# A change to a kernel

A Trainium2 kernel in raw Bass. Each change is traced through the code before it is run; then its result is given, and at the end why.

## The inputs

From the reference program:

~~~python
D_MODEL = 1024
BATCH = 1
SEQ = 128
DEPTH = 2
DEC_BATCH = 1
DEC_SEQ = 128
PAST_LEN = 128
GRID_W = 64
GLA_HEADS = 4
GLA_DK = 64
GLA_DV = 128
GLA_KEY = GLA_HEADS * GLA_DK
GLA_VAL = GLA_HEADS * GLA_DV
GLA_GATE_RANK = 16
GLA_GATE_NORM = 16.0
GLA_CHUNK = 64
CONV_CH = 256
CONV_WIDTH = 31
NA_HEADS = 4
NA_HD = 64
NA_DIM = NA_HEADS * NA_HD
NA_WIN_ROWS = 8
NA_WIN_COLS = 16
NA_QBLOCK = 16
NA_KBLOCK = NA_QBLOCK + NA_WIN_COLS
MIX_WIDTH = GLA_VAL + CONV_CH + NA_DIM
IN_SPLITS = (GLA_KEY, GLA_KEY, GLA_VAL, GLA_VAL, 2 * GLA_GATE_RANK, 2 * CONV_CH, NA_DIM, NA_DIM, NA_DIM)
IN_WIDTH = 2 * GLA_KEY + 2 * GLA_VAL + 2 * GLA_GATE_RANK + 2 * CONV_CH + 3 * NA_DIM
N_EXPERTS = 64
TOP_K = 8
N_GROUPS = 8
TOPK_GROUPS = 4
EXPERT_DIM = 256
SHARED_DIM = 256
ROUTED_SCALE = 2.5
MOE_BLOCK = 128
EPS = 1e-6
kernel_name = 'hybrid_gla_conv_natten_moe_diffusion_step'
~~~

The reference program's inputs, by name, type and shape:

~~~text
x_prompt: float32 [1, 128, 1024]
x_sample: float32 [1, 128, 1024]
state_gla: float32 [1, 2, 2, 4, 64, 128]
cache_na_k: float32 [1, 2, 4, 128, 64]
cache_na_v: float32 [1, 2, 4, 128, 64]
c: float32 [1, 1024]
c_ctx: float32 [1024]
w_ada: float32 [2, 1024, 6144]
b_ada: float32 [2, 6144]
norm_mix: float32 [2, 1024]
norm_ffn: float32 [2, 1024]
w_in: float32 [2, 1024, 2848]
gla_w_gate: float32 [2, 2, 16, 256]
gla_b_gate: float32 [2, 2, 256]
gla_out_norm: float32 [2, 128]
conv_dw: float32 [2, 31, 256]
conv_dw_b: float32 [2, 256]
conv_ln_g: float32 [2, 256]
conv_ln_b: float32 [2, 256]
conv_pw: float32 [2, 256, 256]
na_q_norm: float32 [2, 64]
na_k_norm: float32 [2, 64]
na_rpb: float32 [2, 4, 15, 31]
w_out: float32 [2, 1024, 1024]
router_w: float32 [2, 1024, 64]
router_bias: float32 [2, 64]
exp_w_gate: float32 [2, 64, 1024, 256]
exp_w_up: float32 [2, 64, 1024, 256]
exp_w_down: float32 [2, 64, 256, 1024]
sh_w_gate: float32 [2, 1024, 256]
sh_w_up: float32 [2, 1024, 256]
sh_w_down: float32 [2, 256, 1024]
~~~

## The kernel

This version passes the check below. Parts that the changes do not touch are left out, as marked.

~~~python
import concourse.bass as bass
from concourse import mybir
F32 = mybir.dt.float32
BF16 = mybir.dt.bfloat16
I32 = mybir.dt.int32
U16 = mybir.dt.uint16
ALU = mybir.AluOpType
ACT = mybir.ActivationFunctionType
AX = mybir.AxisListType
P = 128
D = 1024
KT = D // P
DEPTH = 2
STREAMS = 2
HEADS = 4
DK = 64
# ... lines 17 to 22 stand in the diff
GRID_W = 64
WIN_ROWS = 8
WIN_COLS = 16
RPB_COLS = 2 * WIN_COLS - 1
RPB_HEAD = (2 * WIN_ROWS - 1) * RPB_COLS
# ... lines 28 to 32 left out
TOP_GROUPS = 4
FF = 256
# ... lines 35 to 40 stand in the diff
SLOT = 3 * KT * FF
EXPERT_SLOTS = (2, 3, 0, 4, 1)
SLOTS = len(EXPERT_SLOTS)
ADA_CHUNKS = 12
# ... lines 45 to 51 left out
def chunk_list(ada_chunks):
    chunks = [("in", I_CONV), ("in", I_NAX), ("ada", 0), ("in", I_QK), ("ada", 1), ("in", I_V), ("ada", 2), ("in", I_GG)]
    return chunks + [("ada", m) for m in range(3, ada_chunks)] + [("out", half) for half in range(OUT_CHUNKS)] + [("shared", 0)]
CHUNKS = [chunk_list(ada_chunks) for ada_chunks in ADA_MADE]
AT = [{chunk: n for n, chunk in enumerate(chunks)} for chunks in CHUNKS]
# ... lines 57 to 62 stand in the diff
UNITS_IN += [(I_V, 0, 512, False, st) for st in range(STREAMS)]
UNITS_IN += [(I_GG, 0, 512, False, st) for st in range(STREAMS)]
FIRST_QK = 9
LAST_UNIT = [max(u for u, unit in enumerate(UNITS_IN) if unit[0] == c) for c in range(len(IN_CHUNKS))]
# ... lines 67 to 70 left out
G2_BANKS = (0, 1, 3, 7)
G1_BANKS = (2, 3, 0, 1)
# ... lines 73 to 78 left out
WIDE = [sum(ws.count(w) for ws in WIDTHS) for w in range(5)]
def placed():
    at = {w: sum(WIDE[w + 1:]) for w in range(1, 5)}
    experts = []
    for ws in WIDTHS:
        first = 0
# ... lines 85 to 91 left out
LOADED = [(p, r) for p, experts in enumerate(PLACED) for r, first, w in experts]
EXPERT_PASS = [p for p, r in LOADED]
assert sorted(r for p, r in LOADED) == list(range(EXPERTS)) and all(sum(ws) == P // TILE for ws in WIDTHS)
LEFT_ROUNDS = 2
R_DW, R_DWB, R_LNG, R_LNB, R_ON, R_QN, R_KN, R_END = 0, 31, 32, 33, 34, 35, 36, 37
# ... lines 97 to 103 stand in the diff
    proj_done=17, proj_kept=17, z_shown=2, la_log=2, la_ready=2, conv_sig=2, tap=62, conv_ready=1,
# ... lines 105 to 111 stand in the diff
    sh_gu=2, sh_silu=2, sh_act=2, sh_turned=2, sh_kept=2, sh_done=2, G_ready=26, S_ready=26, X_shown=52,
    X_kept=52, gu_done=26, silu_done=26, act_done=26, turned=26, turn_kept=26, Y_shown=52, Y_kept=52,
# ... lines 114 to 116 left out
def rpb_window(rpb, layer, head, half):
    flat = rpb.rearrange("l h r c -> l (h r c)")
    first = head * RPB_HEAD + (WIN_ROWS - 2 + half) * RPB_COLS + (WIN_COLS - 1) - (GRID_W - 1)
# ... lines 120 to 124 left out
def build(nc, A):
    def sb(name, shape, dt=F32):
        return nc.alloc_sbuf_tensor(name, shape, dt)
# ... lines 128 to 131 left out
    current = [0]
    def past(name):
        return PER_LAYER[name] * current[0]
    ring = sb("ring", [P, RING, SLOT])
# ... lines 136 to 138 left out
    ada = store[:, 0:1536].rearrange("p (c n) -> p c n", c=ADA_CHUNKS)
# ... lines 140 to 144 left out
    hT = store[:, 3584:5632].rearrange("p (k n) -> p k n", k=KT)
# ... lines 146 to 152 left out
    v = mid[:, 1024:2048].rearrange("p (s n) -> p s n", s=STREAMS)
# ... lines 154 to 167 stand in the diff
    maskr = sb("maskr", [P, P])
    tri8 = sb("tri8", [P, GROUPS, GROUPS])
    cs = sb("cs", [P, KT, 32])
# ... lines 171 to 177 stand in the diff
    hpad = sb("hpad", [P, 2, STREAMS, P + 2 * HALO])
    gate = sb("gate", [P, STREAMS, EXPERTS])
    ones = sb("ones", [P, P])
    wanted = sb("wanted", [P, LEFT_ROUNDS * P])
# ... lines 182 to 203 left out
    kco = arena.take(HEADS * DK)
    att = p0.rearrange("p (b e) i -> p b e i", b=2)
    qd = p1[:, 2:4, :].rearrange("p b (r i) -> p b r i", r=2)
# ... lines 207 to 213 stand in the diff
    cTok = tm[:, 0:4, :].rearrange("p (s a) n -> p s (a n)", s=2)
    cSq = tm[:, 4:8, :].rearrange("p (s a) n -> p s (a n)", s=2)
    g2 = cat[:, :, :].rearrange("p k n -> p (k n)").rearrange("p (s n) -> p s n", s=2)
# ... lines 217 to 228 left out
    S = tmf[:, 384:640].rearrange("p (s n) -> p s n", s=STREAMS)
    g1 = [tmf[:, 0:512], tmf[:, 512:1024], hflat[:, 1024:1536], hflat[:, 1536:2048]]
# ... lines 231 to 235 left out
    top = naf[:, 384:512].rearrange("p (s g n) -> p s g n", s=2, n=8)
# ... lines 237 to 253 left out
    ps = nc.alloc_psum_tensor("ps", [P, 8, 512], F32)
    def bank(b, lo=0, hi=512):
        return ps[:, b, lo:hi]
    const_steps = [0]
    def step(ins):
        const_steps[0] += 1
        ins.then_inc(s["const_step"], 1)
    def steps_done(eng):
        eng.wait_ge(s["const_step"], const_steps[0])
    def keep(view, cond, fill, base, pattern, mult):
        step(nc.gpsimd.affine_select(out=view, in_=view, compare_op=cond, fill=fill, base=base,
                                     pattern=pattern, channel_multiplier=mult))
    def number(view, pattern, base=0, mult=0):
        step(nc.gpsimd.iota(view, pattern, base=base, channel_multiplier=mult,
                            allow_small_or_imprecise_dtypes=True))
# ... lines 269 to 275 stand in the diff
                last = nc.tensor.matmul(out[32 * c:32 * (c + 1), :], cs[:, kt, :], w[:, kt, P * c:P * (c + 1)],
                                        start=(kt == 0), stop=(kt == KT - 1))
# ... lines 278 to 280 left out
    def ada_columns(which, n):
        return A["w_ada"][which, :, 512 * n:512 * (n + 1)].rearrange("(p k) n -> p k n", k=KT)
    def load_bias(eng, which, lo, hi, sem):
        for c in range(4):
# ... lines 285 to 291 stand in the diff
    first_in = [s["first_in0"], s["first_in1"], s["first_in2"], s["first_in3"]]
    def dma_in(eng, out, in_, sem):
        eng.dma_start(out, in_).then_inc(sem, 16)
# ... lines 295 to 297 left out
        earlier = sum(pre_slot(m) == pre_slot(n) for m in range(n + 1))
# ... lines 299 to 322 left out
            eng.wait_ge(s["sh_done"], past("sh_done") + STREAMS)
# ... lines 324 to 330 stand in the diff
            sp.dma_start(craw[:, 0, 0, :], A["c_ctx"].rearrange("(p k) -> p k", k=KT)).then_inc(s["c_loaded"], 16)
            sp.dma_start(craw[:, 0, 1, :], A["c"][0].rearrange("(p k) -> p k", k=KT)).then_inc(s["c_loaded"], 16)
            for n in range(ADA_FIRST):
                sp.dma_start(ada_weights(n), ada_columns(0, n)).then_inc(first_in[n], 16)
                if n == 1:
                    for st, name in ((0, "x_prompt"), (1, "x_sample")):
                        sp.dma_start(x[:, st, :], A[name][0]).then_inc(s["x_loaded"], 16)
            for layer in range(DEPTH):
# ... lines 339 to 347 left out
                for n in range(PRE[layer]):
# ... lines 349 to 362 left out
                    elif kind == "in":
                        c0, cw = IN_CHUNKS[m]
                        dma_in(sp, slot[:, 0:KT * cw].rearrange("p (k n) -> p k n", k=KT),
                               A["w_in"][layer, :, c0:c0 + cw].rearrange("(k p) n -> p k n", p=P), sem)
                    elif kind == "out":
                        c0 = 512 * m
                        dma_in(sp, slot[:, 0:KT * 512].rearrange("p (k n) -> p k n", k=KT),
                               A["w_out"][layer, :, c0:c0 + 512].rearrange("(k p) n -> p k n", p=P), sem)
# ... lines 371 to 374 left out
                    if n == 1:
                        sp.wait_ge(s["const_set"], len(CONSTANTS))
# ... lines 377 to 380 left out
                        dma_in(sp, vec[R_ON:R_ON + 1, 0:DV], A["gla_out_norm"][layer:layer + 1, :], s["small_in"])
                        dma_in(sp, vec[R_ON:R_ON + 1, DV:2 * DV], A["gla_out_norm"][layer:layer + 1, :], s["small_in"])
                        for r, name in ((R_QN, "na_q_norm"), (R_KN, "na_k_norm")):
                            for j in range(CONV_CH // DK):
# ... lines 385 to 393 stand in the diff
                                       A["state_gla"][0, layer, dr, e::2].rearrange("h d v -> d h v"), s["small_in"])
                        dma_in(sp, wpw[:], A["conv_pw"][layer].rearrange("(c p) n -> p c n", p=P), s["small_in"])
                        dma_in(sp, wr[:], A["router_w"][layer].rearrange("(k p) n -> p k n", p=P), s["small_in"])
                        dma_in(sp, rbias[:], A["router_bias"][layer:layer + 1, :].partition_broadcast(P)[:, 0, :], s["small_in"])
                    if n == PRE_SLOTS:
# ... lines 399 to 402 left out
                        for half in range(2):
                            for hh in range(HEADS):
                                sp.dma_start(
                                    biasr[64 * half:64 * (half + 1), hh, :].rearrange("p (r k) -> p r k", k=GRID_W),
                                    rpb_window(A["na_rpb"], layer, hh, half)).then_inc(s["attn_in"], 16)
# ... lines 408 to 411 left out
                def gate_up_free(k):
# ... lines 413 to 417 left out
                    elif slot == 3:
                        sp.wait_ge(s["st_kept"], past("st_kept") + 1)
                        sp.wait_ge(s["go_ready"], past("go_ready") + STREAMS)
# ... lines 421 to 446 left out
            sp.dma_start(A["y_prompt"][0], x[:, 0, :]).then_inc(s["y_out"], 16)
            sp.dma_start(A["y_sample"][0], x[:, 1, :]).then_inc(s["y_out"], 16)
# ... lines 449 to 457 left out
        def numbers(k, part):
            at, n = ((0, 2), (20, 16), (10, 2), (100, 4), (120, 4), (140, 2))[k]
# ... lines 460 to 469 left out
        def decayed(eng, tt, g):
            st, a, dr = g // 4, g // 2 % 2, g % 2
# ... lines 472 to 474 left out
            q_, k_ = (t[:, a, P * st:P * (st + 1)] for t in (qT, kT))
# ... lines 476 to 486 stand in the diff
        @block.tensor
        def _(pe):
# ... lines 489 to 495 left out
            pe.wait_ge(s["const_set"], len(CONSTANTS))
# ... lines 497 to 505 stand in the diff
                        pe.wait_ge(s["norm_in"], past("norm_in") + 48)
                        nc.tensor.transpose(bank(b, 32, 32 + 2 * KT), gains, ident[0:2 * KT, 0:2 * KT])
                    for i, n in enumerate((6 * k + 2, 6 * k + 3, 6 * k, 6 * k + 1)):
                        last = mm(bank(b, 8 * i, 8 * (i + 1)), ada[:, n, :], pick[:, :, :, 0], start=True, stop=(k == 1))
# ... lines 510 to 521 left out
                def ada_step(m):
# ... lines 523 to 527 left out
                    ada_product(ada_weights(pre_slot(AT[current[0]]["ada", m])), ada_bank(m)).then_inc(s["ada_done"], 1)
# ... lines 529 to 540 left out
                def project(c, units=None):
                    mine = [u for u, unit in enumerate(UNITS_IN) if unit[0] == c]
                    for u in mine if units is None else mine[units]:
# ... lines 544 to 546 left out
                            pe.wait_ge(s["proj_kept"], past("proj_kept") + u - len(PROJ_BANKS) + 1)
                        c0, w, by_channel, st = UNITS_IN[u][1:]
# ... lines 549 to 555 stand in the diff
                            else:
                                last = mm(bank(b, 0, w), hT[:, kt, P * st:P * (st + 1)], wt[:, kt, :],
                                          start=(kt == 0), stop=(kt == KT - 1))
                        last.then_inc(s["proj_done"], 1)
                project(I_CONV, slice(0, 4))
                pe.wait_ge(s["small_in"], past("small_in") + 16 * N_SMALL)
                pe.wait_ge(s["vec_in"], past("vec_in") + 16 * N_VEC)
# ... lines 563 to 568 left out
                for st2 in range(STREAMS):
                    mm(bank(st2), lrT[:, P * st2:P * (st2 + 1)], wg[:], start=True, stop=True).then_inc(s["z_shown"], 1)
# ... lines 571 to 576 left out
                for st in range(STREAMS):
                    for c in range(2):
                        at = 256 * st + P * c
# ... lines 580 to 582 left out
                pe.wait_ge(s["attn_in"], past("attn_in") + 16 * N_ATTN)
                for b, c0 in ((2, 0), (3, 256)):
                    for a in range(PAIRS):
                        for st in range(STREAMS):
                            at = 256 * a + P * st
# ... lines 588 to 594 left out
                for c in range(2):
                    for st in range(STREAMS):
                        at = 256 * c + P * st
# ... lines 598 to 625 left out
                blocks = [(p0[:, i, :]) for i in range(HEADS)]
# ... lines 627 to 631 left out
                def decays(g):
                    st, a, dr = g // 4, g // 2 % 2, g % 2
                    if g:
# ... lines 635 to 642 stand in the diff
                    pe.wait_ge(s["X_ready"], past("X_ready") + g + 1)
                    if g:
                        pe.wait_ge(s["masked"], past("masked") + g)
                    for lv in range(LEVELS + (dr == 0)):
# ... lines 647 to 656 left out
                def outputs(g):
# ... lines 658 to 663 left out
                    pe.wait_ge(s["masked"], past("masked") + g + 1)
                    for e in range(2):
# ... lines 666 to 671 left out
                        last.then_inc(s["o_shown"], 1)
                pe.wait_ge(s["matrices"], 1)
# ... lines 674 to 712 left out
                pe.wait_ge(s["masked"], past("masked") + 8)
# ... lines 714 to 728 left out
                for st in range(STREAMS):
                    pe.wait_ge(s["go_ready"], past("go_ready") + st + 1)
                    for hh in range(HEADS):
# ... lines 732 to 745 stand in the diff
                def logits(st):
                    pe.wait_ge(s["hT_ready"], past("hT_ready") + 2 * STREAMS + 2 * (st + 1))
                    for kt in range(KT):
                        last = mm(bank(2 + 4 * st, 0, EXPERTS), hT[:, kt, P * st:P * (st + 1)], wr[:, kt, :],
                                  start=(kt == 0), stop=(kt == KT - 1))
                    last.then_inc(s["logits_shown"], 1)
                def turn_back(st):
# ... lines 753 to 755 left out
                    last.then_inc(s["h_shown"], 1)
                pe.wait_ge(s["g1_kept"], past("g1_kept") + 4)
# ... lines 758 to 763 left out
                turn_back(1)
# ... lines 765 to 771 stand in the diff
                    for kt in tiles:
                        last = mm(bank(4 + st), hT[:, kt, P * st:P * (st + 1)], gate_up(shared, kt),
                                  start=(kt == 0), stop=(kt == KT - 1))
# ... lines 775 to 787 left out
                pe.wait_ge(s["h_copied"], past("h_copied") + STREAMS)
# ... lines 789 to 813 left out
                def tiles(p):
                    k0 = EXPERT_PASS.index(p)
# ... lines 816 to 926 left out
        def _(act):
            act.wait_ge(s["c_loaded"], 32)
            nc.scalar.activation(craw[:, 1], craw[:, 0], ACT.Sigmoid).then_inc(s["c_sig"], 1)
            def first_kept(n):
                act.wait_ge(s["first_done"], n + 1)
                nc.scalar.copy(ada[:, n, :], bank(FIRST_BANKS[n], 0, P)).then_inc(s["first_kept"], 1)
# ... lines 933 to 935 left out
            act.wait_ge(s["const_set"], len(CONSTANTS))
# ... lines 937 to 941 left out
            for layer in range(DEPTH):
                current[0] = layer
                def two(b):
                    return ps[:, b:b + 2, :].rearrange("p b n -> p (b n)")
# ... lines 946 to 957 left out
                def keep_ada(m):
                    act.wait_ge(s["ada_done"], past("ada_done") + m + 1)
                    nc.scalar.copy(ada[:, (ADA_FIRST + m) % ADA_CHUNKS, :], ada_bank(m)).then_inc(s["ada_kept"], 1)
# ... lines 961 to 965 left out
                def kept(u):
                    c, c0, w, by_channel, st = UNITS_IN[u]
                    act.wait_ge(s["proj_done"], past("proj_done") + u + 1)
# ... lines 969 to 975 stand in the diff
                        last = nc.scalar.mul(qT[:, u - FIRST_QK, :], wide, float(DK) ** -0.5)
                    elif c == I_QK:
                        last = nc.scalar.copy(kT[:, u - FIRST_QK - 2, :], wide)
# ... lines 979 to 1008 left out
                nc.scalar.copy(kcT, bank(1, 0, 256).rearrange("p (a n) -> p a n", a=2)).then_inc(s["nT_ready"], 1)
# ... lines 1010 to 1016 left out
                      .then_inc(s["conv_neg"], 1)
# ... lines 1018 to 1023 stand in the diff
                        for a in range(PAIRS):
# ... lines 1025 to 1033 left out
                nc.scalar.copy(cat[:, 4:6, :], bank(4).rearrange("p (o n) -> p o n", o=2)).then_inc(s["cat_conv"], 1)
                kept(LAST_UNIT[I_GG])
                act.wait_ge(s["pT_shown"], past("pT_shown") + 1)
                nc.scalar.copy(pT, ps[:, 1:4, :].rearrange("p b (i n) -> p (b i) n", n=P)).then_inc(s["pT_ready"], 1)
                keep_ada(3)
                for g in range(8):
                    act.wait_ge(s["decay_shown"], past("decay_shown") + g + 1)
                    if g == 1:
# ... lines 1042 to 1048 stand in the diff
                    elif 2 <= g < 2 + ADA_MADE[layer] - ADA_GLA:
                        keep_ada(ADA_GLA - 2 + g)
                    if g == 1:
                        act.wait_ge(s["pv_shown"], past("pv_shown") + 1)
                        nc.scalar.copy(cat[:, 6:8, :], bank(2).rearrange("p (a n) -> p a n", a=2)).then_inc(s["cat_na"], 1)
# ... lines 1054 to 1059 left out
                nc.scalar.activation(kd.rearrange("p a n -> p (a n)"), bank(1), ACT.Exp).then_inc(s["st_exp"], 1)
                act.wait_ge(s["st_shown"], past("st_shown") + 1)
                act.wait_ge(s["X_ready"], past("X_ready") + 8)
                nc.scalar.copy(hflat[0:DK, 0:1024], ps[0:DK, 0:2, :].rearrange("p b n -> p (b n)")).then_inc(s["st_kept"], 1)
                for st in range(STREAMS):
                    act.wait_ge(s["goT_shown"], past("goT_shown") + st + 1)
                    nc.scalar.mul(cat[:, 0:4, P * st:P * (st + 1)], bank(st).rearrange("p (k n) -> p k n", n=P),
# ... lines 1067 to 1074 stand in the diff
                    nc.scalar.activation(g1[u], x[:, st, 512 * half:512 * (half + 1)], ACT.Square,
                                         accum_out=half_ss[:, u:u + 1]).then_inc(s["square_done"], 1)
# ... lines 1077 to 1087 left out
                def copy_h(st):
                    act.wait_ge(s["h_shown"], past("h_shown") + st + 1)
# ... lines 1090 to 1092 left out
                    last.then_inc(s["h_copied"], 1)
# ... lines 1094 to 1098 left out
                act.wait_ge(s["h_copied"], past("h_copied") + 1)
                split_h(0, 0).then_inc(s["hs1"], 1)
                copy_h(1)
                act.wait_ge(s["h_copied"], past("h_copied") + 2)
                split_h(0, 1).then_inc(s["hs1"], 1)
                for st in range(STREAMS):
# ... lines 1105 to 1113 stand in the diff
                for st in range(STREAMS):
                    act.wait_ge(s["rest2"], past("rest2") + st + 1)
# ... lines 1116 to 1124 left out
                for st in range(STREAMS):
                    act.wait_ge(s["sh_turned"], past("sh_turned") + st + 1)
                    nc.scalar.copy(sh_actT[:, st, :], bank(4 + st, 0, FF)).then_inc(s["sh_kept"], 1)
# ... lines 1128 to 1131 left out
                for p in range(PASSES):
# ... lines 1133 to 1136 left out
                    nc.scalar.copy(turn, bank(5)).then_inc(s["turn_kept"], 1)
# ... lines 1138 to 1144 left out
                with act.If(left_any > 0):
                    with act.Fori(0, EXPERTS) as k:
                        tokens = act.value_load(left_i[0:1, bass.ds(k, 1)], min_val=0, max_val=STREAMS * P)
                        for r in range(LEFT_ROUNDS):
                            m = k * LEFT_ROUNDS + r + 1
                            with act.If(tokens > P * r):
# ... lines 1151 to 1163 left out
                                nc.scalar.copy(turn, bank(5)).then_inc(s["left_kept"], 1)
# ... lines 1165 to 1172 left out
        def _(dve):
# ... lines 1174 to 1184 left out
            for layer in range(DEPTH):
                current[0] = layer
                tt, ts, stt = nc.vector.tensor_tensor, nc.vector.tensor_scalar, nc.vector.scalar_tensor_tensor
                def two(b):
                    return ps[:, b:b + 2, :].rearrange("p b n -> p (b n)")
# ... lines 1190 to 1198 left out
                def diagonal(st, r):
                    ts(diag[:, st, :], ident[:], r, None, ALU.mult).then_inc(s["diag_ready"], 1)
                def keep_hT(k, st):
                    dve.wait_ge(s["hT_shown"], past("hT_shown") + 2 * (STREAMS * k + st) + 2)
                    dve.wait_ge(s["mod_ready"], past("mod_ready") + k + 1)
                    for kt in range(KT // 2, KT):
                        at = P * (kt - KT // 2)
# ... lines 1206 to 1208 left out
                if layer == 0:
                    dve.wait_ge(s["x_loaded"], 32)
                    dve.wait_ge(s["const_set"], len(CONSTANTS))
# ... lines 1212 to 1231 left out
                for t in range(TAPS):
                    for c in range(2):
                        k = 2 * t + c
                        shifted = hpad[:, c, :, t:t + P]
                        wt = vecT[:, c, R_DW + t:R_DW + t + 1]
# ... lines 1237 to 1282 left out
                def combine(g):
                    st, a, dr = g // 4, g // 2 % 2, g % 2
                    dve.wait_ge(s["pair_shown"], past("pair_shown") + 2 * g + 2)
                    if st == 1 and dr == 0:
                        dve.wait_ge(s["o_shown"], past("o_shown") + 2 * (a + 1))
                    def shown(lv):
                        at = P * (lv % 4)
# ... lines 1290 to 1303 left out
                    last.then_inc(s["masked"], 1)
                    dve.wait_ge(s["masked"], past("masked") + g + 1)
# ... lines 1306 to 1308 left out
                dve.wait_ge(s["matrices"], 1)
                for g in range(8):
                    combine(g)
                for st in range(STREAMS):
# ... lines 1313 to 1317 left out
                    dve.wait_ge(s["o_shown"], past("o_shown") + 4 * (st + 1))
# ... lines 1319 to 1327 left out
                    tt(g4, g4, t4, ALU.mult).then_inc(s["go_ready"], 1)
                def mixed(st, half):
                    u = 2 * st + half
                    dve.wait_ge(s["g1_kept"], past("g1_kept") + u + 1)
# ... lines 1332 to 1334 left out
                    tt(xs, xs, g1[u], ALU.add).then_inc(s["x_mid"], 1)
# ... lines 1336 to 1385 left out
                def rest(part, kept, left):
                    for st in range(STREAMS):
                        dve.wait_ge(s[kept], past(kept) + st + 1)
                        tt(h_by_k[:, st], h_by_k[:, st], hs[:, part, st], ALU.subtract).then_inc(s[left], 1)
# ... lines 1390 to 1406 left out
                nc.vector.tensor_copy(order_i, ps[0:EXPERTS, 2, 256:256 + EXPERTS]).then_inc(s["order_ready"], 1)
# ... lines 1408 to 1492 left out
                for st in range(STREAMS):
# ... lines 1494 to 1498 left out
                    tt(x[:, st, :], x[:, st, :], tmflat, ALU.add).then_inc(s["x_done"], 1)
                    dve.wait_ge(s["x_done"], STREAMS * layer + st + 1)
        @block.gpsimd
        def _(pool):
            number(wanted[:], [[1, LEFT_ROUNDS * P]])
            number(expert_no[:], [[0, EXPERTS]], mult=1)
            pool.wait_ge(s["const_set"], len(CONSTANTS))
            keep(ident[:], ALU.not_equal, 1.0, 0, [[-1, P]], 1)
            keep(flip[:], ALU.not_equal, 1.0, -(P - 1), [[1, P]], 1)
# ... lines 1508 to 1515 stand in the diff
            rows = [maskr[64 * half:64 * half + 64, :].rearrange("p (r k) -> p r k", k=GRID_W) for half in range(2)]
            for half in range(2):
                steps_done(pool)
                keep(rows[half][:, :, 0:48], ALU.is_ge, NEVER, -(GRID_W - 1 - 8), [[0, 2], [1, 48]], 1)
# ... lines 1520 to 1526 left out
            for half in range(2):
                steps_done(pool)
                keep(rows[half][:, :, 16:64], ALU.is_ge, NEVER, GRID_W - 1 + 7 - 16, [[0, 2], [-1, 48]], -1)
            steps_done(pool)
            pool.sem_inc(s["built"], 1)
            for layer in range(DEPTH):
                current[0] = layer
                if layer == 0:
                    for lv in range(LEVELS):
                        w = P >> (lv + 1)
                        nb = P // (2 * w)
                        early, late = halves(lv)
                        blocks = [[-2 * w, nb], [0, w]]
                        keep(late[0], ALU.is_ge, 0.0, -w, blocks, 1)
                        keep(early[0], ALU.is_ge, 0.0, -1, [[-2 * w, nb], [-1, w]], 1)
                        keep(early[1], ALU.is_ge, 0.0, 0, [[-2 * w, nb], [-1, w]], 1)
                        keep(late[1], ALU.is_ge, 0.0, -w, blocks, 1)
                        keep(late[2], ALU.is_ge, 0.0, 0, blocks, 1)
                        step(nc.gpsimd.memset(early[2], 0.0))
                        keep(early[3], ALU.is_ge, 0.0, -w, blocks, 1)
                        step(nc.gpsimd.memset(late[3], 0.0))
                    steps_done(pool)
                    for lv in range(LEVELS):
                        w = P >> (lv + 1)
                        nb = P // (2 * w)
                        early, late = halves(lv)
                        blocks_up = [[2 * w, nb], [0, w]]
                        tok_up = [[2 * w, nb], [1, w]]
                        keep(late[0], ALU.is_ge, 0.0, w, tok_up, -1)
                        keep(early[0], ALU.is_ge, 0.0, w - 1, blocks_up, -1)
                        keep(early[1], ALU.is_ge, 0.0, w - 1, blocks_up, -1)
# ... lines 1558 to 1563 stand in the diff
                nc.gpsimd.tensor_tensor(biasr, biasr, maskr[:].unsqueeze(1).broadcast_to([P, HEADS, P]), ALU.add)\
                  .then_inc(s["bias_ready"], 1)
                pool.wait_ge(s["small_in"], past("small_in") + 16 * N_SMALL)
                pool.wait_ge(s["nq_ready"], past("nq_ready") + 1)
                nc.gpsimd.tensor_tensor(kco.rearrange("p (h d) -> p h d", h=HEADS),
                                        nq[:, 0, 256:512].rearrange("p (h d) -> p h d", h=HEADS),
                                        gk[:].unsqueeze(1).broadcast_to([P, HEADS, DK]), ALU.mult).then_inc(s["kco_ready"], 1)
# ... lines 1571 to 1608 left out
~~~

## The check

Each version is built for the chip and then run in the instruction-level simulator with its race detector on. The run must end, and the outputs must be finite and agree with the reference within bounds. A version can fail by a data race, a semaphore race, a deadlock, NaN or inf, wrong values, a read of memory that it has not written, or a refusal by the build. The simulator fills memory that was never written with NaN and refuses most reads of bytes that still belong to an earlier tile.

## Change 1, to the kernel above

~~~diff
--- before.py
+++ after.py
@@ -17,6 +17,8 @@
 DV = 128
 PAIRS = HEADS // 2
 RANK = 16
+LR_TILES = ((0, 3), (3, 6), (6, 8))
+LR_BIAS = 2 * RANK * len(LR_TILES)
 CONV_CH = 256
 TAPS = 31
 HALO = TAPS // 2
@@ -35,6 +37,7 @@
 ROUTED_SCALE = 2.5
 EPS = 1e-6
 LEVELS = 7
+HALF = P // 2
 NEVER = -1e30
 RSQRT_SEED = float(0x5F3759DF)
 RING = 4
@@ -57,6 +60,7 @@
 PRE = [len(chunks) for chunks in CHUNKS]
 ADA_IN = 3
 ADA_GLA = 5
+I_LR = 0
 UNITS_IN = [(I_CONV, 0, 2 * RANK, True, None)] + [(I_CONV, 2 * RANK + P * j, P, True, None) for j in range(4)]
 UNITS_IN += [(I_NAX, c0, w, False, st) for st in range(STREAMS) for c0, w in ((0, 512), (512, 256))]
 UNITS_IN += [(I_QK, P * j, P, True, None) for j in range(4)]
@@ -97,7 +101,7 @@
 LASTING = """left_clear stored const_step x_loaded c_sig c_step y_out c_loaded const_set first_in0 first_in1 first_in2 first_in3
 first_done first_kept matrices built x_done act_step dve_step""".split()
 PER_LAYER = dict(
-    chunk_in0=16 * 7, chunk_in1=16 * 6, chunk_in2=16 * 6, small_in=288, vec_in=128, norm_in=48, attn_in=160,
+    chunk_in0=16 * 7, chunk_in1=16 * 6, chunk_in2=16 * 6, small_in=352, vec_in=128, norm_in=48, attn_in=160,
     shared_in=48, gate_in0=416, gate_in1=384, gate_in2=416, gate_in3=416, gate_in4=416, down_in0=208,
     down_in1=192, down_in2=208, down_in3=208, down_in4=208, ada_done=12, ada_kept=12, bias_in=64,
     square_done=5, mod_shown=2, mod_ready=2, diag_ready=4, hT_shown=8, hT_ready=8, vec_shown=1, vec_ready=1,
@@ -105,7 +109,7 @@
     convT_shown=1, ctok_ready=1, convB_shown=1, conv_neg=2, cact_ready=1, pw_shown=1, cat_conv=1, nq_ready=1,
     kco_ready=1, nT_shown=1, nT_ready=1, bias_ready=1, scores_shown=2, max_ready=2, p_exp=2, p_ready=1,
     pT_shown=1, pT_ready=1, pv_shown=1, cat_na=1, decay_shown=8, E_ready=8, X_ready=8, pair_shown=16,
-    masked=8, o_shown=8, go_ready=2, goT_shown=2, g1_shown=4, g1_kept=4, h_shown=2, h_copied=2,
+    masked=8, o_shown=8, go_ready=2, goT_shown=2, g1_shown=2, g1_kept=4, h_shown=2, h_copied=2,
     cat_gla=2, st_pre=1, st_exp=1, kd_ready=1, st_shown=1, st_kept=1, mix_shown=4, x_mid=4, logits_shown=2,
     scored=2, g2_shown=1, g2_kept=1, hs1=2, hs2=2, hs3=2, ordered=1, tables_shown=1, tables_kept=1,
     order_shown=1, sorted_shown=1, order_ready=1, rest1=2, rest2=2, chosen_ready=1, counted=1, places=1,
@@ -154,14 +158,15 @@
     gg = mid[:, 2048:3072].rearrange("p (s n) -> p s n", s=STREAMS)
     la = mid[:, 3072:4096].rearrange("p (s a n) -> p s a n", s=STREAMS, a=2)
     ci = mid[:, 4096:5120].rearrange("p (a n) -> p a n", a=4)
-    lrT = sb("lrT", [33, STREAMS * P])
+    lrT = sb("lrT", [LR_BIAS + 1, STREAMS * P])
     cat = sb("cat", [P, KT, STREAMS * P])
     sm = sb("sm", [P, 256])
     ident = sb("ident", [P, P])
     flip = sb("flip", [P, P])
     pick = sb("pick", [P, 4, STREAMS, P])
-    mf = sb("mf", [P, LEVELS + 1, P])
-    mb = sb("mb", [P, LEVELS + 1, P])
+    mf = sb("mf", [P, LEVELS, HALF])
+    mb = sb("mb", [P, LEVELS, HALF])
+    mall = sb("mall", [P, 2, P])
     suf = sb("suf", [P, 2, P])
     maskf = sb("maskf", [P, LEVELS + 1, P], BF16)
     maskb = sb("maskb", [P, LEVELS, P], BF16)
@@ -171,7 +176,7 @@
     craw = sb("craw", [P, 3, 2, KT])
     vec = sb("vec", [R_END, CONV_CH])
     vecT = sb("vecT", [P, 2, R_END])
-    wg = sb("wg", [33, 2 * HEADS * DK])
+    wg = sb("wg", [LR_BIAS + 1, 2 * HEADS * DK])
     s0 = sb("s0", [P, 2, HEADS, DV])
     gk = sb("gk", [P, DK])
     rbias = sb("rbias", [P, EXPERTS])
@@ -207,7 +212,9 @@
     assert arena.at <= SLOT
     sq = h[:, :, :].rearrange("p s n -> p (s n)")[:, 0:1024].rearrange("p (s n) -> p s n", s=2)
     nq = h[:, :, :].rearrange("p s n -> p (s n)")[:, 1024:2048].rearrange("p (s n) -> p s n", s=2)
-    E = h[:, :, :].rearrange("p s (l n) -> p s l n", n=P)
+    mf_wide, mb_wide = (ring[:, 3, at:at + LEVELS * P].rearrange("p (l n) -> p l n", n=P)
+                        for at in (4 * 1024, 4 * 1024 + LEVELS * P))
+    E = h[:, :, :].rearrange("p s (b l n) -> p s b l n", b=2, n=HALF)
     X = hT[:, :, :].rearrange("p k n -> p (k n)").rearrange("p (b l n) -> p b l n", b=2, n=P)
     tm = sb("tm", [P, LEVELS + 1, P])
     hflat = h[:, :, :].rearrange("p s n -> p (s n)")
@@ -269,7 +276,7 @@
     def halves(lv):
         w = P >> (lv + 1)
         return ([t[:, lv, :].rearrange("p (b a r) -> p b a r", a=2, r=w)[:, :, a, :]
-                 for t in (mf, mb, maskf, maskb)] for a in range(2))
+                 for t in (mf_wide, mb_wide, maskf, maskb)] for a in range(2))
     def ada_product(w, out):
         for kt in range(KT):
             for c in range(4):
@@ -285,7 +292,7 @@
             eng.dma_start(ada[32 * c + 2:32 * c + 3, lo:hi, :],
                           A["b_ada"][which:which + 1, :].rearrange("l (n c m) -> l n c m", c=4, m=P)[:, lo:hi, c, :])\
                .then_inc(sem, 16)
-    CONSTANTS = ((cs, 0.0), (ident, 0.0), (flip, 0.0), (pick, 0.0), (mf, 1.0), (mb, 1.0), (suf, 1.0), (maskf, 1.0),
+    CONSTANTS = ((cs, 0.0), (ident, 0.0), (flip, 0.0), (pick, 0.0), (mf_wide, 1.0), (mb_wide, 1.0), (mall, 1.0), (suf, 1.0), (maskf, 1.0),
                  (maskb, 1.0), (maskr, 0.0), (tri8, 1.0), (s0, 0.0), (wg, 0.0), (lrT, 1.0), (hpad, 0.0),
                  (ones, 1.0)) + tuple(
                      (caps[:, sum(WIDE[w + 1:]):sum(WIDE[w:])], float(TILE * w)) for w in range(1, 5) if WIDE[w])
@@ -324,7 +331,7 @@
     chunk_in = [s["chunk_in0"], s["chunk_in1"], s["chunk_in2"]]
     gate_in = [s["gate_in0"], s["gate_in1"], s["gate_in2"], s["gate_in3"], s["gate_in4"]]
     down_in = [s["down_in0"], s["down_in1"], s["down_in2"], s["down_in3"], s["down_in4"]]
-    N_SMALL, N_VEC, N_ATTN = 18, 8, 2 * HEADS + 2
+    N_SMALL, N_VEC, N_ATTN = 22, 8, 2 * HEADS + 2
     with nc.Block() as block:
         @block.sync
         def _(sp):
@@ -385,9 +392,10 @@
                                 dma_in(sp, vec[r:r + 1, DK * j:DK * (j + 1)], A[name][layer:layer + 1, :], s["vec_in"])
                         dma_in(sp, gk[:], A["na_k_norm"][layer:layer + 1, :].partition_broadcast(P)[:, 0, :], s["small_in"])
                         for dr in range(2):
-                            dma_in(sp, wg[RANK * dr:RANK * (dr + 1), 256 * dr:256 * (dr + 1)],
-                                   A["gla_w_gate"][layer, dr], s["small_in"])
-                            dma_in(sp, wg[32:33, 256 * dr:256 * (dr + 1)],
+                            for j in range(len(LR_TILES)):
+                                at = 2 * RANK * j + RANK * dr
+                                dma_in(sp, wg[at:at + RANK, 256 * dr:256 * (dr + 1)], A["gla_w_gate"][layer, dr], s["small_in"])
+                            dma_in(sp, wg[LR_BIAS:LR_BIAS + 1, 256 * dr:256 * (dr + 1)],
                                    A["gla_b_gate"][layer, dr:dr + 1, :], s["small_in"])
                             for e in range(2):
                                 dma_in(sp, s0[DK * e:DK * (e + 1), dr, e::2, :],
@@ -476,11 +484,17 @@
             for lv in range(LEVELS):
                 w = P >> (lv + 1)
                 for part, src in ((0, (k_, q_)[dr]), (1, (q_, k_)[dr])):
-                    views = [t.rearrange("p (b a r) -> p b a r", a=2, r=w)[:, :, part, :]
-                             for t in (X[:, dr, lv, :], E[:, dr, lv, :], src)]
+                    if lv == 0:
+                        views = [X[:, dr, 0, w * part:w * (part + 1)], E[:, dr, part, 0, :], src[:, w * part:w * (part + 1)]]
+                    else:
+                        views = [t.rearrange("p (h b a r) -> p h b a r", h=2, a=2, r=w)[:, :, :, part, :]
+                                 for t in (X[:, dr, lv, :], src)]
+                        decay = E[:, dr, :, lv, :].rearrange("p h (b a r) -> p h b a r", a=2, r=w)[:, :, :, part, :]
+                        views = [views[0], decay, views[1]]
                     last = tt(*views, ALU.mult)
             if st == 1:
-                last = tt(qd[:, a, dr, :], E[:, dr, LEVELS, :], q_, ALU.mult)
+                last = tt(qd[:, a, dr, :].rearrange("p (h n) -> p h n", h=2), E[:, dr, :, LEVELS, :],
+                          q_.rearrange("p (h n) -> p h n", h=2), ALU.mult)
             last.then_inc(s["X_ready"], 1)
         def ada_bank(m):
             return bank(0 if m < ADA_IN else 5 if m == ADA_IN else 3, 0, P)
@@ -497,9 +511,13 @@
             for layer in range(DEPTH):
                 current[0] = layer
                 mm = nc.tensor.matmul
-                def show(n, st, b):
-                    for c in range(4):
-                        last = mm(bank(b, P * c, P * (c + 1)), pick[:, c, st, :], ada[:, n, :], start=True, stop=True)
+                def show_g1(st):
+                    for c in range(2):
+                        for half in range(2):
+                            for tile in range(2):
+                                at, r = 256 * half + P * c, slice(HALF * tile, HALF * (tile + 1))
+                                last = mm(bank(G1_BANKS[2 * st + tile], at, at + P), pick[r, 2 * tile + c, st, :],
+                                          ada[r, 4 + half, :], start=True, stop=True)
                     return last
                 def modulation(k, b):
                     if k == 0:
@@ -549,7 +567,13 @@
                         cw = IN_CHUNKS[c][1]
                         wt = ring[:, pre_slot(AT[current[0]]["in", c]), 0:KT * cw].rearrange("p (k n) -> p k n", k=KT)[:, :, c0:c0 + w]
                         b = PROJ_BANKS[u % len(PROJ_BANKS)]
-                        for kt in range(KT):
+                        if u == I_LR:
+                            for i in range(LR_TILES[0][1]):
+                                for j, (k0, k1) in enumerate(LR_TILES):
+                                    if k0 + i < k1:
+                                        last = mm(ps[w * j:w * (j + 1), b, 0:STREAMS * P], wt[:, k0 + i, :], hT[:, k0 + i, :],
+                                                  start=(i == 0), stop=(k0 + i == k1 - 1))
+                        for kt in range(0 if u == I_LR else KT):
                             if by_channel:
                                 last = mm(ps[0:w, b, 0:STREAMS * P], wt[:, kt, :], hT[:, kt, :],
                                           start=(kt == 0), stop=(kt == KT - 1))
@@ -635,8 +659,13 @@
                         pe.wait_ge(s["E_ready"], past("E_ready") + g)
                     m = (mf, mb)[dr]
                     for b in range(2):
-                        last = mm(bank(b), la[:, st, dr, P * a:P * (a + 1)],
-                                  m[:, 4 * b:4 * (b + 1), :].rearrange("p l n -> p (l n)"), start=True, stop=True)
+                        r = slice(HALF * b, HALF * (b + 1))
+                        last = mm(bank(b, 0, LEVELS * HALF), la[r, st, dr, P * a:P * (a + 1)],
+                                  m[r, :, :].rearrange("p l n -> p (l n)"), start=True, stop=True)
+                    if st == 1:
+                        for b in range(2):
+                            last = mm(bank(b, LEVELS * HALF, 512), la[:, st, dr, P * a:P * (a + 1)],
+                                      mall[:, dr, HALF * b:HALF * (b + 1)], start=True, stop=True)
                     last.then_inc(s["decay_shown"], 1)
                 def pairs(g):
                     st, a, dr = g // 4, g // 2 % 2, g % 2
@@ -732,14 +761,12 @@
                         last = nc.tensor.transpose(bank(st, P * hh, P * (hh + 1)), gg[:, st, P * hh:P * (hh + 1)], ident[:])
                     last.then_inc(s["goT_shown"], 1)
                 pe.wait_ge(s["bias_in"], past("bias_in") + 64)
-                for st in range(STREAMS):
-                    for half in range(2):
-                        if st == 1:
-                            pe.wait_ge(s["cat_gla"], past("cat_gla") + half + 1)
-                        show(4 + half, st, G1_BANKS[2 * st + half]).then_inc(s["g1_shown"], 1)
+                show_g1(0).then_inc(s["g1_shown"], 1)
+                pe.wait_ge(s["cat_gla"], past("cat_gla") + STREAMS)
+                show_g1(1).then_inc(s["g1_shown"], 1)
                 for half in range(2):
                     mix(half, 0, range(HEADS)).then_inc(s["mix_shown"], 1)
-                pe.wait_ge(s["g1_kept"], past("g1_kept") + 1)
+                pe.wait_ge(s["g1_kept"], past("g1_kept") + 2)
                 modulation(1, G1_BANKS[0])
                 for half in range(2):
                     mix(half, 1, range(HEADS)).then_inc(s["mix_shown"], 1)
@@ -765,7 +792,10 @@
                 pe.wait_ge(s["h_copied"], past("h_copied") + 1)
                 for st in range(STREAMS):
                     for half in range(2):
-                        last = show(10 + half, st, G2_BANKS[2 * st + half])
+                        for c in range(4):
+                            at, r = P * (2 * st + half), slice(32 * c, 32 * (c + 1))
+                            last = mm(bank(G2_BANKS[c], at, at + P), pick[r, c, st, :], ada[r, 10 + half, :],
+                                      start=True, stop=True)
                 last.then_inc(s["g2_shown"], 1)
                 shared = pre_slot(AT[current[0]]["shared", 0])
                 def shared_gate_up(st, tiles):
@@ -969,7 +999,7 @@
                     b = PROJ_BANKS[u % len(PROJ_BANKS)]
                     wide = bank(b, 0, STREAMS * P)
                     if u == 0:
-                        last = nc.scalar.copy(lrT[0:2 * RANK, :], ps[0:2 * RANK, b, 0:STREAMS * P])
+                        last = nc.scalar.copy(lrT[0:LR_BIAS, :], ps[0:LR_BIAS, b, 0:STREAMS * P])
                     elif c == I_CONV:
                         last = nc.scalar.copy(ci[:, u - 1, :], wide)
                     elif c == I_QK and u < FIRST_QK + 2:
@@ -1018,6 +1048,7 @@
                 act.wait_ge(s["conv_neg"], past("conv_neg") + 2)
                 nc.scalar.activation(csig, cacc[:].rearrange("p c s t -> p c (s t)"), ACT.Sigmoid)\
                   .then_inc(s["conv_sig"], 1)
+                act.wait_ge(s["matrices"], 1)
                 for st in range(STREAMS):
                     act.wait_ge(s["max_ready"], past("max_ready") + st + 1)
                     for e in range(2):
@@ -1042,7 +1073,9 @@
                         act.wait_ge(s["kco_ready"], past("kco_ready") + 1)
                     if g >= 2:
                         act.wait_ge(s["X_ready"], past("X_ready") + g - 1)
-                    nc.scalar.activation(E[:, g % 2, :, :], two(0).rearrange("p (l n) -> p l n", n=P), ACT.Exp)\
+                    levels = LEVELS + g // 4
+                    nc.scalar.activation(E[:, g % 2, :, 0:levels, :],
+                                         ps[:, 0:2, 0:HALF * levels].rearrange("p b (l n) -> p b l n", n=HALF), ACT.Exp)\
                       .then_inc(s["E_ready"], 1)
                     if g == 0:
                         keep_ada(ADA_GLA - 1)
@@ -1067,8 +1100,11 @@
                                   vecT[:, 0, R_ON:R_ON + 1]).then_inc(s["cat_gla"], 1)
                 act.wait_ge(s["go_ready"], past("go_ready") + STREAMS)
                 for u in range(4):
-                    act.wait_ge(s["g1_shown"], past("g1_shown") + u + 1)
-                    nc.scalar.copy(g1[u], bank(G1_BANKS[u])).then_inc(s["g1_kept"], 1)
+                    st, half = u // 2, u % 2
+                    act.wait_ge(s["g1_shown"], past("g1_shown") + st + 1)
+                    first = G1_BANKS[2 * st]
+                    nc.scalar.copy(g1[u].rearrange("p (b n) -> p b n", b=2),
+                                   ps[:, first:first + 2, 256 * half:256 * (half + 1)]).then_inc(s["g1_kept"], 1)
                 def squares(st, half):
                     act.wait_ge(s["x_mid"], past("x_mid") + 2 * st + half + 1)
                     u = 2 * st + half
@@ -1105,9 +1141,9 @@
                     act.wait_ge(s["rest1"], past("rest1") + st + 1)
                     split_h(1, st).then_inc(s["hs2"], 1)
                 act.wait_ge(s["g2_shown"], past("g2_shown") + 1)
-                for st in range(STREAMS):
-                    for half in range(2):
-                        last = nc.scalar.copy(g2[:, st, 512 * half:512 * (half + 1)], bank(G2_BANKS[2 * st + half]))
+                for c in range(4):
+                    last = nc.scalar.copy(g2[:, :, :].rearrange("p s (h c n) -> p (s h) c n", h=2, n=P)[:, :, c, :],
+                                          bank(G2_BANKS[c]).rearrange("p (u n) -> p u n", n=P))
                 last.then_inc(s["g2_kept"], 1)
                 act.wait_ge(s["tables_shown"], past("tables_shown") + 1)
                 nc.scalar.copy(tables, ps[0:EXPERTS, 6, :].rearrange("p (a n) -> p a n", a=4)).then_inc(s["tables_kept"], 1)
@@ -1508,8 +1544,8 @@
             for c in range(4):
                 for st in range(STREAMS):
                     keep(pick[:, c, st, :], ALU.not_equal, 1.0, -(32 * c + st), [[0, P]], 1)
-            keep(mf[:, LEVELS, :], ALU.is_ge, 0.0, 0, [[1, P]], -1)
-            keep(mb[:, LEVELS, :], ALU.is_ge, 0.0, 0, [[-1, P]], 1)
+            keep(mall[:, 0, :], ALU.is_ge, 0.0, 0, [[1, P]], -1)
+            keep(mall[:, 1, :], ALU.is_ge, 0.0, 0, [[-1, P]], 1)
             keep(suf[:, 0, :], ALU.is_ge, 0.0, -1, [[-1, P]], 1)
             keep(suf[:, 1, :], ALU.is_ge, 0.0, -1, [[1, P]], -1)
             step(nc.gpsimd.memset(maskf[:, LEVELS, :], 0.0))
@@ -1558,6 +1594,9 @@
                         keep(late[1], ALU.is_ge, 0.0, w - 1, tok_up, -1)
                         keep(late[2], ALU.is_ge, 0.0, w - 1, blocks_up, -1)
                         keep(early[3], ALU.is_ge, 0.0, 2 * w - 1, blocks_up, -1)
+                    steps_done(pool)
+                    for whole, halved in ((mf_wide, mf), (mb_wide, mb)):
+                        step(nc.gpsimd.tensor_tensor(halved[:], whole[:, :, 0:HALF], whole[:, :, HALF:P], ALU.add))
                     steps_done(pool)
                     pool.sem_inc(s["matrices"], 1)
                 pool.wait_ge(s["attn_in"], past("attn_in") + 16 * N_ATTN)
~~~

### Trace

1. Hunks in order.
- Constants `LR_TILES`, `LR_BIAS` = 96, `HALF` = 64, `I_LR` = 0.
- `small_in` 288 to 352, `g1_shown` 4 to 2 per layer.
- `lrT`, `wg` grow to 97 rows. `mf`, `mb` become [128,7,64]; `mall` [128,2,128] is new.
- `mf_wide`, `mb_wide` are views of `ring[:, 3, 4096:5888]`. `E` becomes [p,s,b,l,64].
- `halves` and `CONSTANTS` use the wide masks; `N_SMALL` 22; gate weights are loaded three times.
- `decayed` reads `E` by halves. `show` gives way to `show_g1` and 32-row products for g2.
- The first projection unit is split over three column tiles; `decays` uses 64-row products; ACT copies for `lrT`, `E`, g1 and g2 follow.
- ACT gains a wait on `matrices`; Pool folds the wide masks.

2. Does the `small_in` count balance? Per `dr` the loads were one weight, one bias and two states, so 8 of 18. They are now 3+1+2, so 12, and 10+12 = 22. 22*16 = 352 agrees with the table.

3. Is the split projection the same sum? `w` is 32. At i=0 the products are kt 0, 3, 6 into partitions 0, 32, 64 with `start`. At i=1 they are 1, 4, 7, where 7 stops tile 2. At i=2 they are 2 and 5 with `stop`; 8 fails `k0 + i < k1`. All eight tiles occur once. The groups lie open in one bank, but the Trainium skill's PSUM page says a start clears bits only on the quadrants written and that different column tiles may use one bank. Each group has its own quadrant. The loop `range(0 if u == I_LR else KT)` then runs zero times, and `last` is kt 5, the last issued; matmuls complete in order per the TensorE page. ACT copies rows 0 to 95, all written.

4. Does the gate product rebuild the gate? `wg` rows 32j+16dr hold the same weight for j = 0, 1, 2, row 96 the bias, and the rest 0.0 from `(wg, 0.0)`. `lrT` row 96 stays 1.0 from `(lrT, 1.0)`, since ACT writes only `lrT[0:LR_BIAS, :]`. Contraction over 97 rows adds the three partial sums times one weight, plus bias. The sum is right.

5. Do the folded masks lose information? Level 0, w=64: `early[0]` keeps t > n and, from the `w - 1` keep, t <= 63; `late[0]` keeps t >= 64 and t <= n. Columns of a half therefore use tokens of that half only. `early[1]` and `late[1]` have the same bounds, t in 0..63 and t >= 64. At level 1, w=32, blocks are 64 wide; at level 6, w=1, 2 wide; none crosses 64. So in `whole[:, :, 0:HALF]` + `whole[:, :, HALF:P]` one addend is zero on each row. A product over rows 64b..64b+63 gives the decays of half b.

6. The inclusive prefix (old level 7) does cross halves. It moved to `mall`, kept with the same condition and multiplied over all 128 rows into columns 448:512 of bank b. It runs only for `st == 1`, the only printed reader being `qd` under `if st == 1`. For g=0 ACT takes `levels` 7, so 448 columns, all written; for g=4 and g=7 it takes 8, so 512. No unwritten column is read.

7. Can the row tiles collide in PSUM? Rows 0..63 go to bank 0 and rows 64..127 to bank 1, so the two different row tiles have separate banks. The later `mall` product spans all rows and shares the array rows of the earlier one in that bank; its `start` clears bits, not data, and nothing accumulates afterwards. The skill's collision case is two different row tiles of one tiling mode, which this is not.

8. Layout of `E`: h has 1024 per s, which is 2*8*64. ACT writes [p,2,levels,64] from `ps[:, 0:2, 0:HALF * levels]`; element (b,l,n) matches. In `decayed` level 0 takes `E[:, dr, part, 0, :]`, with part equal to half. At level 1, b=1, and at level 6, b=32, r=1: operands have at most three free dimensions, which the three 3-D patterns of the skill's scalar-operand page hold. g%2 = dr, so the slot matches.

9. g1: for c', the row 32c'+st with c' = 2*tile+c lies in rows 64*tile..+63. The product lands in bank `G1_BANKS[2 * st + tile]` at 256*half+128c. ACT joins banks `first`, `first+1`: (2,3) then (0,1), adjacent. `g1[u]` gets chunks 0,1 then 2,3 of that half. Each row tile owns a bank.

10. g1 waits. Stream 1 overwrites banks 0 and 1, where `goT` stood; `cat_gla` + 2 precedes both. `modulation(1, G1_BANKS[0])` overwrites bank 2, now read by u=0 and u=1; the wait rose to `g1_kept` + 2, which covers both. Increments are 2 a layer, and ACT waits for st+1: 1,1,2,2. The count agrees.

11. g2: chunk c is in rows 32c..32c+31 and goes alone to `G2_BANKS[c]` at 128*(2st+half). The copy takes `(s h)` with strides 1024 and 512, mergeable, so u = 2s+h. Each bank has one row tile, and the four banks are the ones used before.

12. New Pool instructions: `steps_done(pool)` precedes the folds, so all keeps are complete; another precedes `sem_inc(matrices)`. Pool reads and writes SBUF only. `pe.wait_ge(s["matrices"], 1)` stands before the decays, so `mf` and `mall` are complete when read.

13. Do the wide masks share bytes with a live buffer? 4096+2*896 = 5888 <= 6144. A 512-column ada load takes 8*512 = 4096 elements, so a first load in that slot would end exactly where the masks begin. Later tenants of slot 3 are attention scratch, whose offsets are left out. The softmax writes on ACT now follow `act.wait_ge(s["matrices"], 1)`; `kco` is written by Pool after the folds; expert weights in slot 3 wait for `st_kept` and `go_ready`. The earlier `kcT` copy and the `biasr` load have unprinted addresses, so no overlap follows from printed lines.

14. Does the added ACT wait deadlock? Before `matrices` Pool waits only for `const_set` and its own steps, as far as the lines show. No cycle appears. SBUF use falls: `mf` and `mb` held 2048 floats, and with `mall` now hold 1152.

15. No printed line yields a fault. The riskiest new access is the masks' borrowed place in ring slot 3, closed for the softmax writes by the new `matrices` wait; the rest depends on unprinted scratch offsets. The forecast is that the version passes, with a data race on slot 3 as the main alternative.

Verdict before the run: it passes the check (chance of passing: 80 in 100).

### Result

The version passed the check. It also gave the right result on a Trainium2 chip.

## Why change 1 passed

A near version failed with a data race:

~~~text
RaceCondition: Serialization hazard (Pool instruction with Q7 core 0 reading SBUF partitions 64-79 then Pool instruction with Q7 core 4 reading SBUF partitions 64-79): the earlier instruction is Pool instruction #40 and engine Pool is only synchronized with Pool instructions through #36 when the current instruction issues; two Q7 cores both reading, or both writing, the same 16 SBUF partitions at the same time can corrupt data and hang the Pool engine (seen on trn2 hardware). Make the Pool engine wait for the earlier instruction's completion before it issues the current one.
Earlier instruction:
[cut]
~~~

From that version to this one (the hunks that bear on the fault; one other is left out):

~~~diff
--- before.py
+++ after.py
@@ -213,4 +213,6 @@
     sq = h[:, :, :].rearrange("p s n -> p (s n)")[:, 0:1024].rearrange("p (s n) -> p s n", s=2)
     nq = h[:, :, :].rearrange("p s n -> p (s n)")[:, 1024:2048].rearrange("p (s n) -> p s n", s=2)
+    mf_wide, mb_wide = (ring[:, 3, at:at + LEVELS * P].rearrange("p (l n) -> p l n", n=P)
+                        for at in (4 * 1024, 4 * 1024 + LEVELS * P))
     E = h[:, :, :].rearrange("p s (b l n) -> p s b l n", b=2, n=HALF)
     X = hT[:, :, :].rearrange("p k n -> p (k n)").rearrange("p (b l n) -> p b l n", b=2, n=P)
@@ -275,9 +277,5 @@
         w = P >> (lv + 1)
         return ([t[:, lv, :].rearrange("p (b a r) -> p b a r", a=2, r=w)[:, :, a, :]
-                 for t in (maskf, maskb)] for a in range(2))
-    def half_blocks(t, half, lv):
-        w = P >> (lv + 1)
-        return (t[HALF * half:HALF * (half + 1), lv, :].rearrange("p (b a r) -> p b a r", a=2, r=w)[:, :, a, :]
-                for a in range(2))
+                 for t in (mf_wide, mb_wide, maskf, maskb)] for a in range(2))
     def ada_product(w, out):
         for kt in range(KT):
@@ -1051,4 +1049,5 @@
                 nc.scalar.activation(csig, cacc[:].rearrange("p c s t -> p c (s t)"), ACT.Sigmoid)\
                   .then_inc(s["conv_sig"], 1)
+                act.wait_ge(s["matrices"], 1)
                 for st in range(STREAMS):
                     act.wait_ge(s["max_ready"], past("max_ready") + st + 1)
@@ -1570,9 +1569,4 @@
                 current[0] = layer
                 if layer == 0:
-                    top = [slice(HALF * half, HALF * (half + 1)) for half in range(2)]
-                    keep(mf[top[0], 0, :], ALU.is_ge, 0.0, -1, [[-1, HALF]], 1)
-                    keep(mf[top[1], 0, :], ALU.is_ge, 0.0, 0, [[1, HALF]], -1)
-                    keep(mb[top[0], 0, :], ALU.is_ge, 0.0, 0, [[-1, HALF]], 1)
-                    keep(mb[top[1], 0, :], ALU.is_ge, 0.0, -1, [[1, HALF]], -1)
                     for lv in range(LEVELS):
                         w = P >> (lv + 1)
@@ -1580,16 +1574,12 @@
                         early, late = halves(lv)
                         blocks = [[-2 * w, nb], [0, w]]
-                        for half in range(2 if lv else 0):
-                            blocks_half, tokens_half = [[-2 * w, nb // 2], [0, w]], [[-2 * w, nb // 2], [-1, w]]
-                            early_f, late_f = half_blocks(mf, half, lv)
-                            keep(late_f, ALU.is_ge, 0.0, -w, blocks_half, 1)
-                            keep(early_f, ALU.is_ge, 0.0, -1, tokens_half, 1)
-                            early_b, late_b = half_blocks(mb, half, lv)
-                            keep(early_b, ALU.is_ge, 0.0, 0, tokens_half, 1)
-                            keep(late_b, ALU.is_ge, 0.0, -w, blocks_half, 1)
-                        keep(late[0], ALU.is_ge, 0.0, 0, blocks, 1)
-                        step(nc.gpsimd.memset(early[0], 0.0))
-                        keep(early[1], ALU.is_ge, 0.0, -w, blocks, 1)
-                        step(nc.gpsimd.memset(late[1], 0.0))
+                        keep(late[0], ALU.is_ge, 0.0, -w, blocks, 1)
+                        keep(early[0], ALU.is_ge, 0.0, -1, [[-2 * w, nb], [-1, w]], 1)
+                        keep(early[1], ALU.is_ge, 0.0, 0, [[-2 * w, nb], [-1, w]], 1)
+                        keep(late[1], ALU.is_ge, 0.0, -w, blocks, 1)
+                        keep(late[2], ALU.is_ge, 0.0, 0, blocks, 1)
+                        step(nc.gpsimd.memset(early[2], 0.0))
+                        keep(early[3], ALU.is_ge, 0.0, -w, blocks, 1)
+                        step(nc.gpsimd.memset(late[3], 0.0))
                     steps_done(pool)
                     for lv in range(LEVELS):
@@ -1598,14 +1588,14 @@
                         early, late = halves(lv)
                         blocks_up = [[2 * w, nb], [0, w]]
-                        for half in range(2 if lv else 0):
-                            blocks_half, tokens_half = [[2 * w, nb // 2], [0, w]], [[2 * w, nb // 2], [1, w]]
-                            early_f, late_f = half_blocks(mf, half, lv)
-                            keep(late_f, ALU.is_ge, 0.0, w, tokens_half, -1)
-                            keep(early_f, ALU.is_ge, 0.0, w - 1, blocks_half, -1)
-                            early_b, late_b = half_blocks(mb, half, lv)
-                            keep(early_b, ALU.is_ge, 0.0, w - 1, blocks_half, -1)
-                            keep(late_b, ALU.is_ge, 0.0, w - 1, tokens_half, -1)
-                        keep(late[0], ALU.is_ge, 0.0, w - 1, blocks_up, -1)
-                        keep(early[1], ALU.is_ge, 0.0, 2 * w - 1, blocks_up, -1)
+                        tok_up = [[2 * w, nb], [1, w]]
+                        keep(late[0], ALU.is_ge, 0.0, w, tok_up, -1)
+                        keep(early[0], ALU.is_ge, 0.0, w - 1, blocks_up, -1)
+                        keep(early[1], ALU.is_ge, 0.0, w - 1, blocks_up, -1)
+                        keep(late[1], ALU.is_ge, 0.0, w - 1, tok_up, -1)
+                        keep(late[2], ALU.is_ge, 0.0, w - 1, blocks_up, -1)
+                        keep(early[3], ALU.is_ge, 0.0, 2 * w - 1, blocks_up, -1)
+                    steps_done(pool)
+                    for whole, halved in ((mf_wide, mf), (mb_wide, mb)):
+                        step(nc.gpsimd.tensor_tensor(halved[:], whole[:, :, 0:HALF], whole[:, :, HALF:P], ALU.add))
                     steps_done(pool)
                     pool.sem_inc(s["matrices"], 1)
~~~

The easiest break was building the halved masks on Pool.

The near version built the masks in place on half the partitions. Operands such as `mb[top[1], 0, :]` start at partition 64, so core 0 serves 64-79. The whole-height `keep(late[0], ...)` gives 64-79 to core 4, and no `steps_done(pool)` stands between. The message names core 0 then core 4 on 64-79, with Pool synchronized only through #36. The pair is likely `keep(mb[top[1], 0, :], ...)` and the level-0 `keep(late[0], ...)`: four `top` instructions follow #36, and `range(2 if lv else 0)` is empty at level 0.

This version makes every level mask whole-height, through `for t in (mf_wide, mb_wide, maskf, maskb)`, and folds along the free dimension with `whole[:, :, 0:HALF], whole[:, :, HALF:P]`. All these operands start at partition 0, so the core map never changes. The half-height `rows[half]` instructions remain; each printed one stands behind `steps_done(pool)`, with another before `pool.sem_inc(s["built"], 1)`.

The added `act.wait_ge(s["matrices"], 1)` before the softmax presumably guards the borrowed room in ring slot 3; the scratch offsets are left out, and its removal was not run.

The trace in hindsight. The forecast was right. Step 5 decided the values: no level block below the top crosses column 64, and rows 64b to 64b+63 feed half b only, so the fold adds a zero. The counts also hold: 22 loads, 352, 448 and 512 columns, 5888 of 6144, 2048 against 1152 floats.

The gap is in step 12, which checked Pool's waits and memory but not which Q7 core serves which partitions, the very hazard of the near version. Step 13 rested on left-out scratch offsets ("unprinted addresses") for `kcT` and `biasr`. The pass settles that doubt for the simulator's schedule, and the chip run gave the right result.

To carry over. When Pool work is split by partition halves, check the start partition of each operand against its neighbours on Pool: a half starting at 64 next to a whole-height operand, both read or both written, needs a completed wait or an explicit drain between them, or whole-height operands split along the free dimension.
